# A change to a kernel

A Trainium2 kernel in raw Bass. Each change is traced through the code before it is run; then its result is given, and at the end why.

## The inputs

From the reference program:

~~~python
D_MODEL = 1024
BATCH = 1
SEQ = 256
DEPTH = 2
N_MIXERS = 2
N_A_LAYERS = (DEPTH + 1) // 2
N_B_LAYERS = DEPTH // 2
EPS = 1e-6
D_FF = ((8 * D_MODEL // 3 + 127) // 128) * 128
A_DK = 128
A_DV = 128
A_HEADS = D_MODEL // A_DK
A_CONV = 4
A_CHUNK = 64
B_HD = 64
B_HEADS = D_MODEL // B_HD
B_KV_HEADS = 4
B_WINDOW = 128
B_BLOCK = 128
DEPTH_2 = 1
N_META = 16
CHUNK = 128
META_PAD = (-N_META) % CHUNK
RET_HEADS = 8
RET_DK = 64
RET_DV = 128
RET_QK_W = RET_HEADS * RET_DK
RET_V_W = RET_HEADS * RET_DV
MLA_HEADS = 8
MLA_Q_RANK = 384
MLA_KV_RANK = 256
MLA_NOPE = 64
MLA_ROPE = 32
MLA_DV = 64
MLA_QK = MLA_NOPE + MLA_ROPE
D_FF_2 = ((-(-8 * D_MODEL // 3) + 255) // 256) * 256
ROPE_BASE = 10000.0
RMS_EPS = 1e-6
GN_EPS = 1e-5
SPLIT_SIZES = (RET_QK_W, RET_QK_W, RET_V_W, RET_V_W, MLA_Q_RANK, MLA_KV_RANK, MLA_ROPE, D_MODEL, D_MODEL)
SPLIT_IDX = tuple(int(s) for s in np.cumsum(SPLIT_SIZES)[:-1])
D_IN = int(sum(SPLIT_SIZES))
_drawn_inputs = setup_inputs
def setup_inputs(seed=0):
    out = dict(first_inputs(seed))
    for name, value in second_inputs(seed + 1).items():
        if name != "x":
            out[name + "_2"] = value
    return out
def setup_inputs(seed=0):
    import zlib
    import numpy as np
    out = dict(_drawn_inputs(seed))
    spreads = {}
    factors = {'ffn1_norm': 3.349,
     'ffn2_norm': 4.405,
     'a_out_norm': 4.481,
     'b_sinks': 2.785,
     'norm_mix_w_2': 3.897,
     'ret_gn_w_2': 8.0,
     'mla_q_norm_w_2': 8.0,
     'mla_kv_norm_w_2': 8.0,
     'norm_ffn_w_2': 13.318,
     'b_b_in': 4.777,
     'b_b_out': 4.677}
    for name, (base, spread) in spreads.items():
        noise = np.random.default_rng([zlib.crc32(name.encode()), seed]).standard_normal(out[name].shape)
        drawn = base * np.exp(spread * noise) if base else spread * noise
        out[name] = __import__('jax').numpy.asarray(drawn.astype(out[name].dtype))
    for name, factor in factors.items():
        out[name] = (out[name] * factor).astype(out[name].dtype)
    return out
~~~

## The kernel

This version passes the check below. Parts that the changes do not touch are left out, as marked.

~~~python
from contextlib import ExitStack
import numpy as np
import concourse.bass as bass
from concourse import mybir
F32 = mybir.dt.float32
R32 = mybir.dt.float32r
ALU = mybir.AluOpType
ACT = mybir.ActivationFunctionType
AX = mybir.AxisListType
P = 128
D = 1024
KB = D // P
SEQ = 256
META = 16
TOK = SEQ + META
FF = 2816
HB = FF // P
UNITS = HB // 2
EPS = 1e-6
SLOTS = 4
WIDE = 256
# ... lines 22 to 42 left out
FFN_SPLIT = [6, 6, 5, 5]
# ... lines 44 to 81 left out
VEC_ROWS, VEC_N = {}, 0
# ... lines 83 to 86 left out
    VEC_ROWS[_name] = VEC_N
    VEC_N += _n
CONV_N = 4 * A_QKV // P
NORM_OF = {"F0": "ffn1_norm_0", "A": "mix_norm_0", "F1": "ffn2_norm_0", "F2": "ffn1_norm_1", "B": "mix_norm_1",
# ... lines 91 to 133 left out
def build(nc, dram, out, stages=STAGES):
    ctx = ExitStack()
    with ctx:
        sem_of = {}
        def sem(name):
            if name not in sem_of:
                sem_of[name] = ctx.enter_context(nc.semaphore(name))
            return sem_of[name]
# ... lines 142 to 146 left out
        def place(name, shape, dt=F32, at=None):
            size = 4 * int(np.prod(shape[1:]))
            off = cursor[0] if at is None else at
            if at is None:
                cursor[0] = off + (size + 31) // 32 * 32
            assert off + size <= arena_bytes, (name, off, size)
            top[0] = max(top[0], off + size)
            return nc.alloc_sbuf_tensor_at(name, list(shape), dt, offset=ARENA0 + off)
        BT = 4 * TOK
        raw = place("raw", [P, SLOTS, KB * WIDE])
        whi = place("whi", [P, SLOTS, KB * WIDE], R32)
        wlo = place("wlo", [P, SLOTS, KB * WIDE], R32)
        x = place("x", [P, KB, TOK])
        u_at = cursor[0]
# ... lines 161 to 163 left out
        h2 = place("h2", [P, HB, 2, TOK], R32)
        hhi, hlo = h2[:, :, 0, :], h2[:, :, 1, :]
        std = place("std", [P, TOK])
        rstd = place("rstd", [P, TOK])
        scr_at = cursor[0]
        sq = place("sq", [P, KB, TOK])
        gate_s = place("gate_s", [P, 2, TOK])
# ... lines 171 to 174 left out
        vec = place("vec", [P, VEC_N])
        conv = place("conv", [P, CONV_N])
        eps_t = place("eps_t", [P, 32])
        w_both = eps_t[:, 16:16 + KB]
        kept = {n: place(n, [P, P]) for n in KEPT}
        ident, ones, meanw = kept["ident"], kept["ones"], kept["meanw"]
        m_at = cursor[0]
        ps = ctx.enter_context(nc.psum_tensor("ps", [P, 8, 512], F32))
        slots, first_slot = [], {}
        for st in stages:
            first_slot[st] = len(slots)
            slots += STAGE_SLOTS[st]()
        w_landed = [sem(f"w_landed{i}") for i in range(SLOTS)]
        w_hi = sem("w_hi")
        w_lo = sem("w_lo")
        w_used = sem("w_used")
        PARTS = 4
        MORE = PARTS
        l_half = sem("l_half")
# ... lines 194 to 198 left out
        def load_slot(sp, g, i=None, per=0, dcol=0):
            name, k0, nk, c0, wide = slots[g]
            s = g % SLOTS
            if g == 0 and not per:
                src = dram[name].rearrange("(k p) n -> p k n", p=P)
                for j in range(PARTS):
                    dst = raw[:, 0, part(j)].rearrange("p (k n) -> p k n", k=2)
                    sp.dma_start(dst, src[:, 2 * j:2 * j + 2, bass.ds(c0, wide)]).then_inc(w_landed[j], 16)
                return
            if g < SLOTS and not per:
                sp.wait_ge(w_landed[s], 16)
            if g >= SLOTS or per:
                sp.wait_ge(w_lo, MORE + g - SLOTS + 1 + (per * i if per else 0))
# ... lines 212 to 214 left out
            if g == 1 and not per:
                sp.dma_start(dst[:, 0:nk // 2], src[:, 0:nk // 2]).then_inc(l_half, 16)
                src, dst = src[:, nk // 2:nk], dst[:, nk // 2:nk]
            sp.dma_start(dst, src).then_inc(w_landed[s], 16)
        def round_slot(act, g, i=None, per=0, n=None):
            s, n = g % SLOTS, n or elems(g)
            step = per * i if per else 0
            act.wait_ge(w_landed[s], 16 * (g // SLOTS + (2 if s else 1)) + (16 * (per // SLOTS) * i if per else 0))
            if g >= SLOTS:
                act.wait_ge(w_used, g - SLOTS + 1 + step)
            nc.scalar.activation(whi[:, s, 0:n], raw[:, s, 0:n], ACT.Copy).then_inc(w_hi, 1)
        def rest_slot(dve, g, i=None, per=0, n=None, half=None):
            s, n = g % SLOTS, n or elems(g)
            dve.wait_ge(w_hi, MORE + g + 1 + (per * i if per else 0))
            c = slice(0, n) if half is None else slice(half * n // 2, (half + 1) * n // 2)
            ins = nc.vector.tensor_tensor(wlo[:, s, c], raw[:, s, c], whi[:, s, c].bitcast(F32), ALU.subtract)
            if half != 0:
                ins.then_inc(w_lo, 1)
        class Ahead:
            def __init__(self, eng, split):
                self.eng, self.split, self.done, self.half = eng, split, 0, 0
            def step(self, g):
                if self.done < min(g, len(slots)):
                    self.split(self.eng, self.done, half=self.half)
                    self.done, self.half = self.done + self.half, 1 - self.half
            def to(self, g):
                if self.half:
                    self.step(g)
                while self.done < min(g, len(slots)):
# ... lines 244 to 250 stand in the diff
            c = 0
            for b, o in enumerate(outs):
                m = widths[b] if widths else P
                for k in range(nk):
                    if ready and b == 0 and k % ready[2] == 0:
                        pe.wait_ge(ready[0], ready[1] + k // ready[2] + 1)
# ... lines 257 to 262 stand in the diff
                    hi, lo = rhs[0][:, k_first + k, tok], rhs[1][:, k_first + k, tok]
                    nc.tensor.matmul(o, whi[:, s, w], hi, start=(first and k == 0), stop=False)
                    nc.tensor.matmul(o, whi[:, s, w], lo, start=False, stop=False)
                    ins = nc.tensor.matmul(o, wlo[:, s, w], hi, start=False, stop=(last and k == nk - 1))
                c += m
                if block_done is not None and b == 0:
                    ins.then_inc(block_done, 1)
            ins.then_inc(w_used, 1)
        norm_no = {}
        for st in list(stages) + ["end"]:
            norm_no[st] = len(norm_no)
        tok_of = {st: slice(0, TOK) if st == "R" else slice(META, TOK) for st in STAGES}
        tok_of["end"] = slice(META, TOK)
        QT = slice(META, TOK)
        Q_TILES = [(META, P), (META + P, P)]
        s_x = sem("s_x")
        s_uhi = sem("s_uhi")
        s_ulo = sem("s_ulo")
        s_sq = sem("s_sq")
        s_sq2 = sem("s_sq2")
        s_both = sem("s_both")
        s_fold = sem("s_fold")
        s_sum = sem("s_sum")
        s_std = sem("s_std")
        s_rstd = sem("s_rstd")
        SUM_BANK = 7
        no_split = ("N", "end")
        in_two = ("F0", "A", "B", "N", "R", "end")
        def sums_to(st, through=False):
            return sum(2 if q in in_two else 1 for q in norm_no if norm_no[q] < norm_no[st] + through)
        def folds_to(st):
            return sum(3 if q in in_two else 4 for q in norm_no if norm_no[q] < norm_no[st])
# ... lines 295 to 299 left out
        def scaled_high(act, st, c):
            tok, w0 = tok_of[st], VEC_ROWS[NORM_OF[st if st in NORM_OF else "end"]]
            act.wait_ge(s_x, 4 * norm_no[st] + c + 1)
# ... lines 303 to 307 left out
        def sq_count(st):
            return 4 * (norm_no[st] - (norm_no[st] > norm_no["R"]))
        def squares_of(st):
            return sq2 if st == "R" else sq
        def only_squares(act, st, c):
            tok, n = tok_of[st], 4 * norm_no[st] + c
            if n >= 4:
                act.wait_ge(s_sum, sums_to(st))
            nc.scalar.activation(sq[:, 2 * c:2 * c + 2, tok], x[:, 2 * c:2 * c + 2, tok], ACT.Square).then_inc(s_sq, 1)
        def low_part(dve, st, c):
            tok, w0 = tok_of[st], VEC_ROWS[NORM_OF[st]]
# ... lines 319 to 324 left out
        def fold_squares(pool, st):
            tok, n, sq = tok_of[st], folds_to(st), squares_of(st)
            pairs = (1, 2) if st in in_two else (1, 2, 3)
            for i, c in enumerate(pairs):
                if st == "R":
                    pool.wait_ge(s_sq2, c + 1)
                else:
                    pool.wait_ge(s_sq, sq_count(st) + c + 1)
                if i:
                    pool.wait_ge(s_fold, n + i)
                nc.gpsimd.tensor_tensor(sq[:, 0:2, tok], sq[:, 0:2, tok], sq[:, 2 * c:2 * c + 2, tok],
                                        ALU.add).then_inc(s_fold, 1)
            pool.wait_ge(s_fold, n + len(pairs))
            nc.gpsimd.tensor_tensor(sq[:, 0, tok], sq[:, 0, tok], sq[:, 1, tok], ALU.add).then_inc(s_fold, 1)
        def add_squares(pe, st, last):
            tok, n, sq, two = tok_of[st], folds_to(st), squares_of(st), st in in_two
            bank = SUM_BANK - (st == "R")
            if last:
                if st == "R":
                    pe.wait_ge(s_sq2, 4)
                else:
                    pe.wait_ge(s_sq, sq_count(st) + 4)
            else:
                pe.wait_ge(s_fold, n + (3 if two else 4))
            for k in (6, 7) if last else (0,):
                ins = nc.tensor.matmul(ps[:, bank, tok], ones[:, :], sq[:, k, tok], start=not last, stop=(k == 7 or not two))
            ins.then_inc(s_sum, 1)
# ... lines 352 to 371 left out
        def stage_opening(pe, st, first, second, between=None):
# ... lines 373 to 393 left out
            pe.wait_ge(s_x, 4 * norm_no["N" if st == "R" else st] + 4)
# ... lines 395 to 400 left out
        def sums(pe, st):
            add_squares(pe, st, False)
            if st in in_two:
                add_squares(pe, st, True)
        def root(act, st):
            tok = tok_of[st]
            act.wait_ge(s_sum, sums_to(st, True))
            if norm_no[st]:
                act.wait_ge(s_rstd, norm_no[st])
            nc.scalar.activation(std[:, tok], ps[:, SUM_BANK, tok], ACT.Sqrt, scale=1.0 / D,
                                 bias=eps_t[:, 0:1]).then_inc(s_std, 1)
        def reciprocal_root(dve, st):
            tok = tok_of[st]
            dve.wait_ge(s_std, norm_no[st] + 1)
            nc.vector.reciprocal(rstd[:, tok], std[:, tok]).then_inc(s_rstd, 1)
        def over_pair(ap, shape):
            return ap.unsqueeze(1).broadcast_to(shape)
# ... lines 418 to 424 stand in the diff
        s_add = sem("s_add")
        s_low = sem("s_low")
        s_hid = sem("s_hid")
        s_hhi = sem("s_hhi")
        s_h = sem("s_h")
        ffn_no = {}
        for st in stages:
            if st[0] == "F":
                ffn_no[st] = len(ffn_no)
        def halves(bank):
            return ps[:, bank, :].rearrange("p (a t) -> p a t", a=2)
        def glu_banks(u):
            return 4 * (u % 2)
        def glu_products(pe, st, u, i=None, between=None):
            g, tok, b0 = first_slot[st] + 2 * u, tok_of[st], glu_banks(u)
            per = 4 if i is not None else 0
            if u >= 1 or i is not None:
                pe.wait_ge(s_up, UNITS * ffn_no[st] + u + (2 * i if i is not None else 0))
# ... lines 443 to 447 left out
        def glu_silu(act, st, u, i=None):
            n, k, k4 = UNITS * ffn_no[st] + u, (2 * i if i is not None else 0), (4 * i if i is not None else 0)
            g, tok, b0 = first_slot[st] + 2 * u, tok_of[st], glu_banks(u)
# ... lines 451 to 453 left out
            nc.scalar.activation(gate_s[:, :, tok], ps[:, b0:b0 + 2, SEQ:], ACT.Copy).then_inc(s_low, 1)
# ... lines 455 to 457 left out
            nc.scalar.activation(gate_a[:, :, tok], gate_s[:, :, tok], ACT.Silu).then_inc(s_act, 1)
            act.wait_ge(w_used, g + 2 + k4)
            nc.scalar.activation(up_s[:, :, tok], ps[:, b0 + 2:b0 + 4, SEQ:], ACT.Copy).then_inc(s_low, 1)
        def glu_hidden(dve, st, u, i=None):
            tok, b0 = tok_of[st], glu_banks(u)
# ... lines 463 to 465 left out
            add = (2 * UNITS + 4) * ffn_no[st] + 2 * u + 2 * k
            dve.wait_ge(s_low, 2 * (n + k) + 1)
            nc.vector.tensor_tensor(gate_s[:, :, tok], ps[:, b0:b0 + 2, 0:SEQ], gate_s[:, :, tok], ALU.add).then_inc(s_add, 1)
            dve.wait_ge(s_add, add + 1)
            nc.vector.tensor_tensor(gate_s[:, :, tok], gate_s[:, :, tok], r, ALU.mult).then_inc(s_gate, 1)
            dve.wait_ge(s_low, 2 * (n + k) + 2)
            nc.vector.tensor_tensor(up_s[:, :, tok], ps[:, b0 + 2:b0 + 4, 0:SEQ], up_s[:, :, tok], ALU.add).then_inc(s_up, 1)
            dve.wait_ge(s_up, n + 2 + k)
            nc.vector.tensor_tensor(up_s[:, :, tok], up_s[:, :, tok], r, ALU.mult).then_inc(s_add, 1)
            dve.wait_ge(s_add, add + 2)
# ... lines 476 to 481 left out
            nc.vector.tensor_tensor(hlo[:, blocks, tok], hid[:, :, tok], hhi[:, blocks, tok].bitcast(F32),
                                    ALU.subtract).then_inc(s_h, 1)
        def out_g0(st, n_pair):
            return first_slot[st] + len(STAGE_SLOTS[st]()) - 4 * n_pair
        def out_banks(c, st=None):
            if st == "A":
                return (4, 0, 4, 2)[c]
            return (5, 2)[c % 2] if st == "B" else 4 - 2 * (c % 2)
        def split_by(st, n_pair, c):
            return out_g0(st, n_pair) + (n_pair * (c + 1) + 2 if n_pair > 1 else 4 if c < 2 else 6)
        def out_update(dve, st, nxt, c, n_pair, scale):
            g, tok, b0 = out_g0(st, n_pair) + n_pair * c, QT, out_banks(c, st)
            if st != "F4" or c < 3:
                dve.wait_ge(w_used, g + n_pair)
            if st == "B":
                for b in range(2):
                    k = 2 * c + b
                    w = VEC_ROWS["b_b_out"] + k
                    ins = nc.vector.scalar_tensor_tensor(x[:, k, tok], ps[:, b0 + b, tok], vec[:, w:w + 1],
                                                         x[:, k, tok], ALU.add, ALU.add)
                ins.then_inc(s_x, 1)
                return
# ... lines 504 to 518 stand in the diff
                dve.wait_ge(s_add, (2 * UNITS + 4) * ffn_no[st] + 2 * UNITS + c + 1)
                nc.vector.scalar_tensor_tensor(xs, ps[:, b0:b0 + 2, 0:SEQ], scale, xs, ALU.mult, ALU.add).then_inc(s_x, 1)
                return
            nc.vector.scalar_tensor_tensor(xs, ps[:, b0:b0 + 2, tok], scale, xs, ALU.mult, ALU.add).then_inc(s_x, 1)
        def next_of(st):
            n = list(stages) + ["end"]
            return n[n.index(st) + 1]
        def ffn_load(sp, st):
            g0 = first_slot[st]
            for g in range(g0, g0 + 2 if g0 >= SLOTS else g0 + 6):
                load_slot(sp, g)
            lo = 0 if g0 >= SLOTS else 1
            with sp.Fori(lo, UNITS // 2) as i:
                for j in range(4):
                    load_slot(sp, g0 + 2 + j, i, per=4, dcol=2 * WIDE)
            with sp.Fori(0, 2) as i:
                for j in range(8):
                    load_slot(sp, g0 + 2 * UNITS + j, i, per=8, dcol=2 * WIDE)
        def ffn_act(act, st, ahead):
            g0, nxt = first_slot[st], next_of(st)
# ... lines 539 to 548 left out
        def both_squares(act, c):
            w0 = VEC_ROWS[NORM_OF["N"]]
            act.wait_ge(s_x, 4 * norm_no["N"] + c + 1)
# ... lines 552 to 558 left out
            for k in (2 * c, 2 * c + 1):
                ins = nc.scalar.activation(sq2[:, k, QT], x[:, k, QT], ACT.Square, scale=vec[:, w0 + k:w0 + k + 1])
# ... lines 561 to 566 left out
            ins.then_inc(s_ulo, 1)
        def meta_split(dve):
            f, r = [VEC_ROWS[NORM_OF[st]] for st in ("N", "R")]
            nc.vector.tensor_tensor(w_both, vec[:, f:f + KB], vec[:, r:r + KB], ALU.mult).then_inc(s_both, 1)
            t, hi, lo = sq2[:, :, 0:META], uhi[:, :, 0:META], ulo[:, :, 0:META]
            w = vec[:, r:r + KB].unsqueeze(2).broadcast_to([P, KB, META])
            nc.vector.tensor_tensor(t, x[:, :, 0:META], w, ALU.mult).then_inc(s_both, 1)
            dve.wait_ge(s_both, 2)
            nc.vector.tensor_copy(hi, t).then_inc(s_both, 1)
            dve.wait_ge(s_both, 3)
            nc.vector.tensor_tensor(lo, t, hi.bitcast(F32), ALU.subtract).then_inc(s_both, 1)
# ... lines 578 to 587 stand in the diff
                ins = nc.scalar.activation(y[:, k, QT], x[:, k, QT], ACT.Copy, scale=vec[:, w0 + k:w0 + k + 1])
            ins.then_inc(s_yw, 1)
        def out_act(act, st, nxt, n_pair, ahead):
            for c in range(4):
                ahead.to(split_by(st, n_pair, c))
                if nxt == "end":
                    end_squares(act, c)
                elif nxt == "N":
                    both_squares(act, c)
                else:
                    squares(act, nxt, c)
        def ffn_dve(dve, st, ahead):
            g0, nxt = first_slot[st], next_of(st)
            ahead.to(g0 + 4)
            reciprocal_root(dve, st)
            dve.wait_ge(s_rstd, norm_no[st] + 1)
            glu_hidden(dve, st, 0)
            with dve.Fori(0, UNITS // 2) as i:
# ... lines 606 to 613 left out
        def out_dve(dve, st, nxt, n_pair, scale, ahead):
            for c in range(4):
                if st not in ("B", "R"):
                    ahead.to(split_by(st, n_pair, c))
                out_update(dve, st, nxt, c, n_pair, scale)
                ahead.to(split_by(st, n_pair, c))
                if nxt == "N":
                    low_of_both(dve, c)
                elif nxt not in no_split:
                    low_part(dve, nxt, c)
        def ffn_pe(pe, st):
            g0, tok, nxt = first_slot[st], tok_of[st], next_of(st)
            if st == stages[0]:
                first_blocks(pe)
                sums(pe, st)
            else:
                rest = stage_opening(pe, st, (g0, [halves(b) for b in range(2)]), (g0 + 1, [halves(2 + b) for b in range(2)]))
                rest().then_inc(w_used, 1)
                sums(pe, st)
            with pe.Fori(0, UNITS // 2) as i:
                glu_products(pe, st, 1, i, between=lambda: pe.wait_ge(s_std, norm_no[st] + 1))
# ... lines 635 to 640 stand in the diff
                    k, b0 = 0, out_banks(c)
# ... lines 642 to 649 stand in the diff
            for c in range(4):
                if c >= 2:
                    pe.wait_ge(s_x, 4 * norm_no[nxt] + c - 1)
                k, b0 = 0, out_banks(c)
                for m, n in enumerate(splits):
                    slot_blocks(pe, g0 + len(splits) * c + m, [ps[:, b0 + b, tok] for b in range(2)], rhs, tok=tok,
                                k_first=k, first=(m == 0), last=(m == len(splits) - 1), ready=ready if c == 0 else None)
                    k += n
        y = place("y", [P, KB, TOK], at=scr_at + KB * BT)
        warm = place("warm", [P, 512], at=h_at + 40 * BT)
        std1 = place("std1", [P, TOK], at=h_at + 33 * BT)
# ... lines 661 to 667 stand in the diff
            for c in range(4):
                act.dma_start(x[:, 2 * c:2 * c + 2, :], dram["x"][:, 2 * c:2 * c + 2, :]).then_inc(l_x[c], 16)
        def other_loads(pool):
            for c in range(4):
                pool.wait_ge(l_x[c], 16)
                nc.gpsimd.memset(eps_t[:, 4 + c:5 + c], 0.0).then_inc(s_x, 1)
            for name in KEPT:
                pool.dma_start(kept[name][:, :], dram[name]).then_inc(l_ones, 16)
            pool.dma_start(conv[:, :], dram["vectors"][:, VEC_N:]).then_inc(la_tab, 16)
        def first_pe(pe):
            pe.wait_ge(s_up, 1)
            for i in range(3):
                nc.tensor.matmul(ps[:, 6, :], warm[:, 0:P], warm[:, :], start=True, stop=True)
        def first_dve(dve, ahead):
            nc.vector.memset(eps_t[:, 0:1], EPS)
            nc.vector.memset(eps_t[:, 1:2], GN_EPS)
            nc.vector.memset(eps_t[:, 2:3], 1.0)
# ... lines 685 to 691 left out
            for c in range(2):
                h = slice(c * HALF, (c + 1) * HALF)
                dve.wait_ge(w_hi, PARTS + c + 1)
                nc.vector.tensor_tensor(wlo[:, 1, h], raw[:, 1, h], whi[:, 1, h].bitcast(F32), ALU.subtract).then_inc(w_lo, 1)
            ahead.done = 2
        def first_act(act, ahead):
# ... lines 698 to 700 left out
            for c in range(PARTS):
                act.wait_ge(w_landed[c], 16)
                nc.scalar.activation(whi[:, 0, part(c)], raw[:, 0, part(c)], ACT.Copy).then_inc(w_hi, 1)
                scaled_high(act, stages[0], c)
            for c in range(2):
# ... lines 706 to 710 left out
                nc.scalar.activation(whi[:, 1, h], raw[:, 1, h], ACT.Copy).then_inc(w_hi, 1)
# ... lines 712 to 714 left out
        def both_roots_act(act):
            act.wait_ge(s_both, 6)
            nc.scalar.activation(std[:, :], std[:, :], ACT.Sqrt).then_inc(s_std, 1)
            nc.scalar.activation(std1[:, QT], ps[:, SUM_BANK, QT], ACT.Sqrt, scale=1.0 / D, bias=eps_t[:, 0:1]).then_inc(s_std, 1)
        def both_roots_dve(dve):
            m2 = ps[:, SUM_BANK - 1, :]
            dve.wait_ge(s_sum, sums_to("N", True))
            dve.wait_ge(s_rstd, norm_no["N"])
            nc.vector.tensor_scalar(rstd[:, QT], ps[:, SUM_BANK, QT], EPS / D, EPS * EPS, ALU.mult, ALU.add).then_inc(s_both, 1)
            dve.wait_ge(s_sum, sums_to("R", True))
            dve.wait_ge(s_both, 5)
            nc.vector.tensor_scalar(std[:, 0:META], m2[:, 0:META], 1.0 / D, EPS, ALU.mult, ALU.add)
            nc.vector.scalar_tensor_tensor(std[:, QT], m2[:, QT], 1.0 / D, rstd[:, QT], ALU.mult, ALU.add).then_inc(s_both, 1)
            dve.wait_ge(s_std, norm_no["N"] + 1)
            nc.vector.reciprocal(rstd[:, :], std[:, :]).then_inc(s_rstd, 1)
        def text_root(dve):
            dve.wait_ge(s_std, norm_no["R"] + 1)
            nc.vector.reciprocal(std1[:, QT], std1[:, QT]).then_inc(s_rstd, 1)
        def text_scaled(dve, c):
            w0 = VEC_ROWS[NORM_OF["N"]]
            dve.wait_ge(s_rstd, norm_no["R"] + 1)
            dve.wait_ge(s_sq2, 4)
            for k in (2 * c, 2 * c + 1):
# ... lines 738 to 770 stand in the diff
        a_off = [m_at]
        def small(name, shape, dt=F32):
            size = (4 * int(np.prod(shape[1:])) + 31) // 32 * 32
            t = place(name, shape, dt, at=a_off[0])
            a_off[0] += size
            return t
        if "A" in stages:
            a_tab = {n: small(f"at_{n}", [P, P if n in ("cum", "a_mask") else 64]) for n in TABLES_OF["A"]}
            a_sz = small("a_sz", [P, AH, SEQ])
            a_dec = small("a_dec", [P, 2, 4, P])
            a_pre = place("a_pre", [P, 2, 2, SEQ + 4], at=scr_at + KB * BT)
# ... lines 782 to 827 left out
        sa = {n: sem("sa_" + n) if "A" in stages else None for n in (
# ... lines 829 to 858 left out
        def a_pool(pool):
            for n in TABLES_OF["A"]:
                pool.dma_start(a_tab[n][:, :], dram[n]).then_inc(la_tab, 16)
            pool.wait_ge(s_x, 4 * norm_no["A"] + 4)
            pool.dma_start(a_par[:, 0, :], dram["a_A_log"].broadcast_to([P, AH])).then_inc(la_tab, 16)
            pool.dma_start(a_par[:, 1, :], dram["a_dt_bias"].broadcast_to([P, AH])).then_inc(la_tab, 16)
# ... lines 865 to 879 left out
        def a_pe(pe):
# ... lines 881 to 919 left out
            def turn_y(i):
# ... lines 921 to 928 left out
                if i >= 2:
                    pe.wait_ge(sa["xt"], i - 1)
# ... lines 931 to 972 left out
            for q in range(steps + 1):
                if q < steps:
                    g = q % AG
                    pe.wait_ge(sa["xt"], q + 1)
# ... lines 977 to 1016 left out
            pe.wait_ge(sa["xt"], steps)
# ... lines 1018 to 1048 left out
            gd = g0 + 17
# ... lines 1050 to 1066 left out
            pe.wait_ge(w_lo, MORE + gd + 1)
# ... lines 1068 to 1072 left out
            pe.wait_ge(w_lo, MORE + gd + 2)
# ... lines 1074 to 1077 left out
            for c in range(2, 4):
                pe.wait_ge(w_lo, MORE + gd + c + 1)
                pe.wait_ge(s_x, 4 * norm_no[next_of("A")] + c - 1)
                out_part(c, [0, 1], range(0, KB)).then_inc(w_used, 1)
        def a_act(act, ahead):
# ... lines 1083 to 1089 left out
            def turned(p):
                act.wait_ge(sa["tt"], p)
                bank, n = pair_bank_of(p), 2 * ((p - 1) % 4)
                src = four(bank)
                if p <= 8:
                    for t in range(2):
                        for b in range(2):
                            ins = nc.scalar.activation(a_junk[:, p % 4, 2 * t + b], src[:, 2 * t + b], ACT.Square,
                                                       accum_out=a_ss[:, (p - 1) // 4, t, n + b:n + b + 1])
                    if p <= 4:
                        kt = a_kt[:, :, :].rearrange("p (t h) c -> p t h c", t=2)
                        ins = nc.scalar.activation(kt[:, :, n:n + 2], src.rearrange("p (t b) c -> p t b c", t=2), ACT.Copy)
                else:
                    for t in range(2):
                        for b in range(2):
                            ins = nc.scalar.activation(a_vb[:, AH * t + n + b], src[:, 2 * t + b], ACT.Copy,
                                                       scale=a_sn[:, t, n + b:n + b + 1])
                ins.then_inc(sa["te"], 1)
# ... lines 1108 to 1116 left out
            def inverse_turned(r):
                act.wait_ge(sa["yt"], r + 1)
                g, rows = r % AG, slice(0, P) if r < steps - AG else slice(0, 64)
                nc.scalar.activation(a_X[rows, 4 * g:4 * g + 4], four64((2, 0)[r % 2], rows), ACT.Copy).then_inc(sa["xt"], 1)
# ... lines 1121 to 1290 left out
                    nc.vector.tensor_tensor(a_b[:, :, :], a_G[:, 0:2, :], a_sp[:, :, 0:AH], ALU.add).then_inc(sa["sp"], 1)
# ... lines 1292 to 1362 left out
                nc.vector.tensor_copy(a_S[:, 4 * q:4 * q + 4], four(SCAN_BANK["S", q])).then_inc(sa["scv"], 1)
# ... lines 1364 to 1382 left out
        if "B" in stages:
# ... lines 1384 to 1400 left out
            B_IN = (0, 5, 2)
# ... lines 1402 to 1421 left out
        def b_pe(pe):
# ... lines 1423 to 1477 left out
            gd = g0 + 6
            def out_part(c, blocks, ks):
                b0 = out_banks(c, "B")
# ... lines 1481 to 1525 left out
        def b_act(act, ahead):
# ... lines 1527 to 1531 left out
            w0 = VEC_ROWS["b_b_in"]
# ... lines 1533 to 1540 left out
            for i in range(PAIRS + LAG + 1):
# ... lines 1542 to 1557 left out
                if i < PAIRS:
# ... lines 1559 to 1561 left out
                    for e in range(2):
                        h = 2 * i + e
                        for t in range(2):
                            nc.scalar.activation(b_p[:, i % 3, e, Q_PARTS[t]], b_s[:, i % 2, e, Q_PARTS[t]], ACT.Exp, scale=-1.0,
                                                 bias=b_nm[:, h, t:t + 1], accum_out=b_sum[:, h, t:t + 1])
# ... lines 1567 to 1569 left out
        def b_dve(dve, ahead):
# ... lines 1571 to 1575 left out
            for m in range(3):
# ... lines 1577 to 1581 left out
                b0 = B_IN[m]
# ... lines 1583 to 1712 left out
        M_BANK = (0, 6)
# ... lines 1714 to 1752 left out
        def r_pe(pe):
# ... lines 1754 to 1808 left out
            for m in range(HEAD0):
                if m >= 3:
                    pe.wait_ge(sr["in"], m - 2)
                b0 = in_bank(m)
# ... lines 1813 to 1887 left out
            s, nk = (gu + 1) % SLOTS, 2
# ... lines 1889 to 1947 left out
            def mla_product(c, ks):
                s, b0 = (gm + c) % SLOTS, M_BANK[c % 2]
# ... lines 1950 to 2007 left out
        def r_act(act, ahead):
# ... lines 2009 to 2020 left out
            def high_heads(i):
                act.wait_ge(sr["y"], 2 * i + 2)
                nc.scalar.activation(r_yh[:, i:i + 5:4, QT], r_srg[:, 2 * i:2 * i + 2, QT], ACT.Copy).then_inc(sr["yh"], 1)
# ... lines 2024 to 2028 left out
            for m in range(HEAD0):
                ahead.to(g0 + m + 3)
                if 5 <= m <= 8:
# ... lines 2032 to 2036 left out
                    nc.scalar.activation(r_v[0:META, 2, f].rearrange("p (b c) -> p b c", b=2), ps[0:META, 6:8, 2 * P:3 * P],
                                         ACT.Copy).then_inc(sr["vc"], 1)
# ... lines 2039 to 2042 left out
            nc.scalar.activation(r_csq[:, 3:5, :], r_c[:, 3:5, :], ACT.Square).then_inc(sr["csq"], 1)
            for m in range(HEAD0, IN_R):
# ... lines 2045 to 2047 left out
                if 1 <= h <= RH:
# ... lines 2049 to 2051 left out
                    nc.scalar.activation(r_o[:, y_of(h - 1), 0:SEQ], ps[:, 2, at:at + SEQ], ACT.Copy).then_inc(sr["oc"], 1)
# ... lines 2053 to 2057 left out
                if m == HEAD0 + 4:
                    act.wait_ge(sr["bn"], RH)
                    nc.scalar.activation(r_rs[:, 0:4, :], r_mv[:, 0:4, :, 1], ACT.Sqrt, bias=eps_t[:, 1:2]).then_inc(sr["sdv"], 1)
# ... lines 2061 to 2065 left out
                if h == RH:
                    act.wait_ge(sr["bn"], 2 * RH)
                    nc.scalar.activation(r_rs[:, 4:8, :], r_mv[:, 4:8, :, 1], ACT.Sqrt, bias=eps_t[:, 1:2]).then_inc(sr["sdv"], 1)
                if m == HEAD0 + RH:
                    act.wait_ge(sr["cn"], 2)
                    act.wait_ge(sr["o"], RH)
                    nc.scalar.activation(r_cqh[:, :, QT], r_c[:, 0:3, QT], ACT.Copy).then_inc(sr["ch"], 1)
                    nc.scalar.activation(r_ckh[:, :, tok], r_c[:, 3:5, :], ACT.Copy).then_inc(sr["ch"], 1)
# ... lines 2074 to 2082 left out
                nc.scalar.activation(dst, r_t[:, m % 2, :, QT], ACT.Tanh, scale=0.5).then_inc(sr["act"], 1)
# ... lines 2084 to 2088 left out
            nc.scalar.activation(r_kc[NOPE:MQK, :, :], kr, ACT.Copy).then_inc(sr["kc"], 1)
            act.wait_ge(w_used, gu + 1)
            kv = r_kc[0:NOPE, :, :].rearrange("p (b e) t -> p b e t", e=2)
            nc.scalar.activation(kv[:, :, 1, :], ps[NOPE:P, 0:4, tok], ACT.Copy).then_inc(sr["kc"], 1)
            ahead.to(gr + 2)
            gm = gr + 4
            for h in range(MH + 2):
                if h < MH:
# ... lines 2097 to 2099 left out
                    for t in range(2):
                        ins = nc.scalar.activation(r_p[:, h % 2, t, :], ps[:, t, tok], ACT.Exp, scale=MQK ** -0.5,
                                                   bias=r_st[:, 1, h, t:t + 1], accum_out=r_st[:, 2, h, t:t + 1])
# ... lines 2103 to 2108 left out
                if 1 <= h <= MH:
# ... lines 2110 to 2113 left out
                    nc.scalar.activation(r_pt2[0:META, g % 2, :], ps[0:META, 3, 0:SEQ], ACT.Copy).then_inc(sr["pta"], 1)
                if h >= 3 and h % 2 == 1:
                    pair = (h - 3) // 2
                    act.wait_ge(sr["ov"], pair + 1)
                    nc.scalar.activation(r_oh[:, pair, QT], ps[:, 4 + pair % 2, 0:SEQ], ACT.Copy).then_inc(sr["oh"], 1)
                ahead.to(gr + 2 + (h + 1) // 2 + (h >= 6) + (h == 8))
            go = gm + 4
            for c in range(4):
                ahead.to(go + (1, 2, 2, 3)[c])
                act.wait_ge(sr["ga"], c + 1)
                nc.scalar.activation(r_mh[:, 2 * c:2 * c + 2, QT], r_gm[:, 2 * c:2 * c + 2, QT], ACT.Copy, scale=0.5).then_inc(sr["mh"], 1)
            out_act(act, "R", next_of("R"), 1, ahead)
        def r_dve(dve, ahead):
# ... lines 2127 to 2129 left out
            dve.wait_ge(s_rstd, norm_no["N"] + 1)
# ... lines 2131 to 2136 left out
            def rope(src, rot, cos, sin, dst, tmp, s_done):
# ... lines 2138 to 2141 left out
                nc.vector.tensor_tensor(dst, tmp[0], tmp[1], ALU.add).then_inc(s_done, 1)
# ... lines 2143 to 2181 left out
            def evicted(m):
# ... lines 2183 to 2185 left out
                b0 = in_bank(m)
# ... lines 2187 to 2203 left out
            def gate_of(m):
# ... lines 2205 to 2207 left out
                nc.vector.scalar_tensor_tensor(s2, s2, 1.0, r_t[:, m % 2, :, QT], ALU.add, ALU.mult).then_inc(sr["sg"], 1)
# ... lines 2209 to 2229 left out
            for m in range(HEAD0, IN_R):
# ... lines 2231 to 2235 left out
                if m == 17 or m == 20:
                    half = slice(0, 4) if m == 17 else slice(4, 8)
                    dve.wait_ge(sr["sdv"], 1 + m // 20)
                    nc.vector.reciprocal(r_rs[:, half, :], r_rs[:, half, :]).then_inc(sr["rs"], 1)
# ... lines 2240 to 2263 left out
                if m == 17 or m == 18:
# ... lines 2265 to 2267 left out
                    nc.vector.reciprocal(r_csd[:, i, tm], r_csd[:, i, tm]).then_inc(sr["cl"], 1)
# ... lines 2269 to 2286 left out
            def turned_sum(c):
# ... lines 2288 to 2290 left out
                nc.vector.tensor_tensor(q4, q4, r_rt[c][rr, :, :], ALU.add).then_inc(sr["qr"], 1)
# ... lines 2292 to 2299 left out
            for h in range(MH + 3):
# ... lines 2301 to 2324 left out
                if h < MH:
                    dve.wait_ge(sr["ex"], h + 1)
                    nc.vector.reciprocal(r_st[:, 3, h, 0:2], r_st[:, 2, h, 0:2]).then_inc(sr["rp"], 1)
# ... lines 2328 to 2336 left out
            def gated(c):
                s2 = slice(2 * c, 2 * c + 2)
                dve.wait_ge(w_used, gm + c + 1)
                nc.vector.scalar_tensor_tensor(r_gm[:, s2, QT], r_gm[:, s2, QT], 1.0, ps[:, M_BANK[c % 2]:M_BANK[c % 2] + 2, 0:SEQ],
                                               ALU.add, ALU.mult).then_inc(sr["gm"], 1)
# ... lines 2342 to 2361 left out
        def _(sp):
            for st in stages:
                if st[0] == "F":
                    ffn_load(sp, st)
                elif st in mixer_load:
                    mixer_load[st](sp)
            last_store(sp)
        @block.gpsimd
        def _(pool):
            other_loads(pool)
            for st in stages:
                if st == "R":
                    r_tables(pool)
# ... lines 2375 to 2381 stand in the diff
        def _(act):
            ahead = Ahead(act, round_slot)
            first_loads(act)
            first_act(act, ahead)
            for st in stages:
                if st[0] == "F":
                    ffn_act(act, st, ahead)
                elif st == "N":
                    continue
                else:
                    mixer_act[st](act, ahead)
            last_act(act)
# ... lines 2394 to 2416 left out
def kernel(**inputs):
# ... lines 2418 to 2432 left out
    q = arrays["w_uq_2"].reshape(Q_RANK, MH, MQK)
    half = NOPE + ROPE // 2
    arrays["w_uq_2"] = np.concatenate([q, q[:, :, half:], q[:, :, NOPE:half]], 2).reshape(Q_RANK, MH * P)
    for name in ("final_norm", "norm_mix_w_2", "norm_ffn_w_2", "norm_final_w_2", "ret_gn_w_2", "mla_q_norm_w_2",
                 "mla_kv_norm_w_2", "a_out_norm", "b_b_in", "b_b_out"):
        vectors[name] = columns(f(name))
    arrays["vectors"] = np.concatenate([vectors[name] for name in VEC_ROWS] + [vectors["a_w_conv"]], 1)
    for name in ("a_A_log", "a_dt_bias", "b_sinks", "ret_decay_fwd_2", "ret_decay_bwd_2"):
        arrays[name] = f(name).reshape(1, -1)
    arrays.update(constants())
    arrays = {k: np.ascontiguousarray(v) for k, v in arrays.items()}
# ... lines 2444 to 2450 stand in the diff
~~~

## The check

Each version is built for the chip and then run in the instruction-level simulator with its race detector on. The run must end, and the outputs must be finite and agree with the reference within bounds. A version can fail by a data race, a semaphore race, a deadlock, NaN or inf, wrong values, a read of memory that it has not written, or a refusal by the build. The simulator fills memory that was never written with NaN and refuses most reads of bytes that still belong to an earlier tile.

## Change 1, to the kernel above

~~~diff
--- before.py
+++ after.py
@@ -244,7 +244,7 @@
                     self.split(self.eng, self.done)
                     self.done += 1
         def slot_blocks(pe, g, outs, rhs, widths=None, i=None, per=0, k_first=0, first=True, last=True, tok=None,
-                        ready=None, block_done=None):
+                        ready=None, block_done=None, plain=None):
             name, k0, nk, c0, wide = slots[g]
             s = g % SLOTS
             pe.wait_ge(w_lo, MORE + g + 1 + (per * i if per else 0))
@@ -257,6 +257,11 @@
                     w = slice(k * wide + c, k * wide + c + m)
                     if len(rhs) == 1:
                         both = rhs[0][:, k_first + k, :, tok]
+                        if b == plain:
+                            nc.tensor.matmul(o[:, 0], whi[:, s, w], both[:, 0], start=(first and k == 0), stop=False)
+                            nc.tensor.matmul(o[:, 0], whi[:, s, w], both[:, 1], start=False, stop=False)
+                            ins = nc.tensor.matmul(o[:, 0], wlo[:, s, w], both[:, 0], start=False, stop=(last and k == nk - 1))
+                            continue
                         nc.tensor.matmul(o, whi[:, s, w], both, start=(first and k == 0), stop=False)
                         ins = nc.tensor.matmul(o[:, 0], wlo[:, s, w], both[:, 0], start=False, stop=(last and k == nk - 1))
                         continue
@@ -418,7 +423,9 @@
         s_first = sem("s_first")
         s_xh = sem("s_xh")
         s_yw = sem("s_yw")
-        s_yp = sem("s_yp")
+        s_yt = sem("s_yt")
+        s_yf = sem("s_yf")
+        s_yd = sem("s_yd")
         s_gate = sem("s_gate")
         s_act = sem("s_act")
         s_up = sem("s_up")
@@ -504,15 +511,16 @@
             xs = x[:, 2 * c:2 * c + 2, tok]
             if st == "F4" and c == 3:
                 n = (2 * UNITS + 4) * ffn_no[st] + 2 * UNITS + c
-                for b in range(2):
-                    xb = x[:, 2 * c + b, tok]
-                    if b == 0:
-                        dve.wait_ge(s_first, 4)
-                    else:
-                        dve.wait_ge(w_used, g + n_pair)
-                    nc.vector.scalar_tensor_tensor(xb, ps[:, b0 + b, SEQ:], scale, xb, ALU.mult, ALU.add).then_inc(s_add, 1)
-                    dve.wait_ge(s_add, n + b + 1)
-                    nc.vector.scalar_tensor_tensor(xb, ps[:, b0 + b, 0:SEQ], scale, xb, ALU.mult, ALU.add).then_inc((s_xh, s_x)[b], 1)
+                xb = x[:, 6, tok]
+                dve.wait_ge(s_first, 4)
+                nc.vector.scalar_tensor_tensor(xb, ps[:, b0, SEQ:], scale, xb, ALU.mult, ALU.add).then_inc(s_add, 1)
+                dve.wait_ge(s_add, n + 1)
+                nc.vector.scalar_tensor_tensor(xb, ps[:, b0, 0:SEQ], scale, xb, ALU.mult, ALU.add).then_inc(s_xh, 1)
+                dve.wait_ge(w_used, g + n_pair)
+                for t, (t0, size) in enumerate(Q_TILES):
+                    xt = x[:, 7, t0:t0 + size]
+                    nc.vector.scalar_tensor_tensor(xt, ps[:, b0 + 1, t * P:t * P + size], scale, xt, ALU.mult,
+                                                   ALU.add).then_inc(s_x, 1)
                 return
             if st[0] == "F":
                 nc.vector.scalar_tensor_tensor(xs, ps[:, b0:b0 + 2, SEQ:], scale, xs, ALU.mult, ALU.add).then_inc(s_add, 1)
@@ -578,10 +586,13 @@
         def end_squares(act, c):
             w0 = VEC_ROWS[NORM_OF["end"]]
             if c == 3:
+                nc.scalar.activation(eps_t[:, 9:10], eps_t[:, 2:3], ACT.Sqrt)
                 act.wait_ge(s_xh, 1)
-                nc.scalar.activation(sq[:, 6, QT], x[:, 6, QT], ACT.Square)
-                act.wait_ge(s_x, 4 * norm_no["end"] + 4)
-                nc.scalar.activation(sq[:, 7, QT], x[:, 7, QT], ACT.Square).then_inc(s_sq, 1)
+                nc.scalar.activation(sq[:, 6, QT], x[:, 6, QT], ACT.Square).then_inc(s_sq, 1)
+                nc.scalar.activation(y[:, 6, QT], x[:, 6, QT], ACT.Copy, scale=vec[:, w0 + 6:w0 + 7]).then_inc(s_yw, 1)
+                for t, (t0, size) in enumerate(Q_TILES):
+                    act.wait_ge(s_x, 4 * norm_no["end"] + 4 + t)
+                    nc.scalar.activation(sq[:, 7, t0:t0 + size], x[:, 7, t0:t0 + size], ACT.Square).then_inc(s_sq, 1)
                 return
             squares(act, "end", c)
             for k in (2 * c, 2 * c + 1):
@@ -635,6 +646,18 @@
                 glu_products(pe, st, 2, i)
             gd, n0 = g0 + 2 * UNITS, UNITS * ffn_no[st]
             pe.wait_ge(s_up, n0 + UNITS)
+            if st == "F4":
+                for c in range(4):
+                    pe.wait_ge(s_x, 4 * norm_no[nxt] + c - 1)
+                    k, b0 = 0, out_banks(c)
+                    for m, n in enumerate(FFN_SPLIT):
+                        if c == 0:
+                            pe.wait_ge(s_h, n0 + (k + n + 1) // 2)
+                        end = m == len(FFN_SPLIT) - 1
+                        slot_blocks(pe, gd + 4 * c + m, [halves(b0 + b) for b in range(2)], (h2,), tok=tok, k_first=k,
+                                    first=(m == 0), last=end, block_done=s_first if end else None, plain=1 if c == 3 else None)
+                        k += n
+                return
             with pe.Fori(0, 2) as i:
                 for c in range(2):
                     pe.wait_ge(s_x, 4 * norm_no[nxt] + c - 1 + 2 * i)
@@ -642,8 +665,7 @@
                     for m, n in enumerate(FFN_SPLIT):
                         pe.wait_ge(s_h, n0 + (k + n + 1) // 2)
                         slot_blocks(pe, gd + 4 * c + m, [halves(b0 + b) for b in range(2)], (h2,), tok=tok,
-                                    i=i, per=8, k_first=k, first=(m == 0), last=(m == len(FFN_SPLIT) - 1),
-                                    block_done=s_first if st == "F4" and m == len(FFN_SPLIT) - 1 else None)
+                                    i=i, per=8, k_first=k, first=(m == 0), last=(m == len(FFN_SPLIT) - 1))
                         k += n
         def out_pe(pe, st, splits, rhs, ready=None):
             g0, tok, nxt = out_g0(st, len(splits)), QT, next_of(st)
@@ -661,7 +683,10 @@
         l_vec, l_ones, la_tab = sem("l_vec"), sem("l_ones"), sem("la_tab")
         l_x = [sem(f"l_x{c}") for c in range(4)]
         LA = 16 * (len(TABLES_OF["A"]) + 3)
-        s_y = sem("s_y")
+        y_out = place("y_out", [P, 2, D], at=u_at)
+        y_ss = place("y_ss", [P, 4], at=u_at + 4 * 2 * D)
+        diag7 = y[:, 7, 0:P]
+        Y_BANKS = [(0, 1), (6, 7)]
         s_out = sem("s_out")
         def first_loads(act):
             act.dma_start(vec[:, :], dram["vectors"][:, 0:VEC_N]).then_inc(l_vec, 16)
@@ -738,33 +763,64 @@
                 ins = nc.vector.scalar_tensor_tensor(x[:, k, QT], x[:, k, QT], vec[:, w0 + k:w0 + k + 1], std1[:, QT], ALU.mult,
                                                      ALU.mult)
             ins.then_inc(s_x, 1)
+        def last_pool(pool):
+            w7 = VEC_ROWS[NORM_OF["end"]] + 7
+            pool.wait_ge(s_h, UNITS * (ffn_no["F4"] + 1))
+            nc.gpsimd.tensor_tensor(diag7, ident[:, :], vec[:, w7:w7 + 1].broadcast_to([P, P]), ALU.mult)
+            fold_squares(pool, "end")
+            n = folds_to("end") + 3
+            pool.wait_ge(s_sq, sq_count("end") + 4)
+            pool.wait_ge(s_fold, n)
+            nc.gpsimd.tensor_tensor(sq[:, 0, QT], sq[:, 0, QT], sq[:, 6, QT], ALU.add).then_inc(s_fold, 1)
+        def last_pe(pe):
+            def turned(k, t):
+                t0 = Q_TILES[t][0]
+                return nc.tensor.transpose(ps[:, Y_BANKS[k // 4][t], k % 4 * P:k % 4 * P + P], y[:, k, t0:t0 + P], ident[:, :])
+            for c in range(2):
+                pe.wait_ge(s_yw, c + 1)
+                for k in ((0, 1), (2,))[c]:
+                    for t in range(2):
+                        turned(k, t)
+            pe.wait_ge(s_fold, folds_to("end") + 4)
+            for t, (t0, size) in enumerate(Q_TILES):
+                nc.tensor.matmul(ps[:, 4 + t, 0:1], sq[:, 0, t0:t0 + size], ones[:, 0:1], start=True, stop=False)
+            for t, (t0, size) in enumerate(Q_TILES):
+                pe.wait_ge(s_sq, sq_count("end") + 5 + t)
+                ins = nc.tensor.matmul(ps[:, 4 + t, 0:1], sq[:, 7, t0:t0 + size], ones[:, 0:1], start=False, stop=True)
+            ins.then_inc(s_sum, 1)
+            for t in range(2):
+                turned(3, t).then_inc(s_yt, 1)
+            pe.wait_ge(s_yw, 4)
+            for t, (t0, size) in enumerate(Q_TILES):
+                for k in range(4, 7):
+                    turned(k, t)
+                nc.tensor.matmul(ps[:, Y_BANKS[1][t], 3 * P:4 * P], x[:, 7, t0:t0 + size], diag7, start=True,
+                                 stop=True).then_inc(s_yt, 1)
+        def last_act(act):
+            act.wait_ge(s_sum, sums_to("end") + 1)
+            nc.scalar.activation(y_ss[:, 0:2], ps[:, 4:6, 0], ACT.Sqrt, scale=1.0 / D, bias=eps_t[:, 0:1]).then_inc(s_std, 1)
+            act.wait_ge(s_rstd, norm_no["end"] + 1)
+            for hf in range(2):
+                act.wait_ge(s_yt, 2 * hf + 2)
+                nc.scalar.activation(y_out[:, 1, 512 * hf:512 * hf + 512], ps[:, Y_BANKS[hf][1], :], ACT.Copy,
+                                     scale=y_ss[:, 3:4]).then_inc(s_yf, 1)
+            act.wait_ge(s_yf, 2)
+            act.dma_start(out[P:2 * P, 512:1024], y_out[:, 1, 512:1024]).then_inc(s_out, 16)
         def last_dve(dve):
-            reciprocal_root(dve, "end")
+            dve.wait_ge(s_std, norm_no["end"] + 1)
+            nc.vector.reciprocal(y_ss[:, 2:4], y_ss[:, 0:2]).then_inc(s_rstd, 1)
             dve.wait_ge(s_rstd, norm_no["end"] + 1)
-            for c in range(3):
-                dve.wait_ge(s_yw, c + 1)
-                yc = y[:, 2 * c:2 * c + 2, QT]
-                nc.vector.tensor_tensor(yc, yc, over_pair(rstd[:, QT], [P, 2, SEQ]), ALU.mult).then_inc(s_y, 1)
-        def last_pool(pool):
-            w0, yc = VEC_ROWS[NORM_OF["end"]], y[:, 6:8, QT]
-            w = vec[:, w0 + 6:w0 + 8].unsqueeze(2).broadcast_to([P, 2, SEQ])
-            pool.wait_ge(s_xh, 1)
-            pool.wait_ge(s_x, 4 * norm_no["end"] + 4)
-            nc.gpsimd.tensor_tensor(yc, x[:, 6:8, QT], w, ALU.mult).then_inc(s_yp, 1)
-            pool.wait_ge(s_yp, 1)
-            pool.wait_ge(s_rstd, norm_no["end"] + 1)
-            nc.gpsimd.tensor_tensor(yc, yc, over_pair(rstd[:, QT], [P, 2, SEQ]), ALU.mult).then_inc(s_yp, 1)
-        def last_pe(pe):
-            sums(pe, "end")
-        def last_act(act):
-            root(act, "end")
+            for hf in range(2):
+                dve.wait_ge(s_yt, 2 * hf + 1)
+                nc.vector.tensor_scalar(y_out[:, 0, 512 * hf:512 * hf + 512], ps[:, Y_BANKS[hf][0], :], y_ss[:, 2:3], None,
+                                        ALU.mult).then_inc(s_yd, 1)
         def last_store(sp):
-            for c in range(4):
-                if c < 3:
-                    sp.wait_ge(s_y, c + 1)
-                else:
-                    sp.wait_ge(s_yp, 2)
-                sp.dma_start(out[:, 2 * c:2 * c + 2, :], y[:, 2 * c:2 * c + 2, META:]).then_inc(s_out, 16)
+            sp.wait_ge(s_yd, 1)
+            sp.dma_start(out[0:P, 0:512], y_out[:, 0, 0:512]).then_inc(s_out, 16)
+            sp.wait_ge(s_yf, 1)
+            sp.dma_start(out[P:2 * P, 0:512], y_out[:, 1, 0:512]).then_inc(s_out, 16)
+            sp.wait_ge(s_yd, 2)
+            sp.dma_start(out[0:P, 512:1024], y_out[:, 0, 512:1024]).then_inc(s_out, 16)
             sp.wait_ge(s_out, 64)
         mixer_load, mixer_pool, mixer_act, mixer_dve, mixer_pe = {}, {}, {}, {}, {}
         AG = 4
@@ -2375,7 +2431,6 @@
                 fold_squares(pool, st)
                 if st in mixer_pool:
                     mixer_pool[st](pool)
-            fold_squares(pool, "end")
             last_pool(pool)
             pool.wait_ge(l_ones, 48)
         @block.scalar
@@ -2444,7 +2499,7 @@
     nc = bacc.Bacc("TRN2", target_bir_lowering=False, num_devices=1)
     dram = {k: nc.dram_tensor(f"in_{k}", v.shape, mybir.dt.from_np(v.dtype), kind="ExternalInput").ap()
             for k, v in arrays.items()}
-    out = nc.dram_tensor("out_y", (P, KB, SEQ), F32, kind="ExternalOutput").ap()
+    out = nc.dram_tensor("out_y", (SEQ, D), F32, kind="ExternalOutput").ap()
     build(nc, dram, out)
     r = run_bass_kernel_spmd(nc, [{f"in_{k}": v for k, v in arrays.items()}], core_ids=[0])
-    return np.ascontiguousarray(r.results[0]["out_y"].transpose(2, 1, 0).reshape(1, SEQ, D))
+    return np.ascontiguousarray(r.results[0]["out_y"].reshape(1, SEQ, D))
~~~

### Trace

1. The diff, hunk by hunk.
 - `slot_blocks` gains `plain`. For block `b == plain` it issues three matmuls into `o[:, 0]` instead of a double-width one plus one.
 - `s_yp` and `s_y` go; `s_yt`, `s_yf`, `s_yd` come.
 - `out_update`, F4 c=3: block 7 is now updated in two token tiles, each with `s_x` +1.
 - `end_squares`, c=3: a dummy Sqrt into `eps_t[:, 9:10]`, `s_sq` after block 6, `y[:, 6]` with `s_yw`, and two tile squares with `s_sq`.
 - `ffn_pe`, F4: output loop unrolled, with `plain=1` for c=3.
 - New `y_out`, `y_ss` at `u_at`, `diag7` in `y[:, 7]`, `Y_BANKS` 0, 1, 6, 7.
 - New `last_pool`, `last_pe`, `last_act`, `last_dve`, `last_store`; `fold_squares` moves inside `last_pool`; output becomes (SEQ, D).

2. Unrolled F4 loop. The old slot index was `gd + 4*c + m` plus 8 per trip of `i`; now c runs 0..3, so indices are gd+0..gd+15, the same. Over four values the old `s_x` waits `c - 1 + 2 * i` are -1, 0, 1, 2, and the new `c - 1` gives the same. `w_lo` waits `MORE + g + 1` match. Banks from `4 - 2 * (c % 2)` are 4, 2, 4, 2. The dropped `s_h` waits for c>0 are covered by c=0, which ends at n0 + (22+1)//2 = n0+11. `w_used` still gets one increment per slot.

3. `plain` at c=3: b=0 runs normally in bank 2 and its last `ins` increments `s_first`. The four c values give 4, and DVE waits 4. For b=1 `continue` stays within the k loop with `ins` set, so `w_used` lands on the last plain matmul. Sum: whi·hi + whi·lo + wlo·hi, all in columns 0:256 of bank 3. `start` is on k==0 of m==0 only. DVE reads `ps[:, b0 + 1, t * P:t * P + size]`, columns 0:128 and 128:256, all written. Does it miss the upper half? That half held the lo product, now accumulated below. Closed.

4. `s_x` for "end", base 4n: c=0..2 give 4n+3, tile 0 gives 4n+4, tile 1 gives 4n+5. ACT waits `4 * norm_no["end"] + 4 + t`, which matches. No later stage counts from it. While DVE reads bank 2 after `s_first` 4, PE writes bank 3: different banks. Bank 3 is read after `w_used` reaches `g + n_pair`.

5. `s_sq`, base S = `sq_count("end")`: c=0..2 give S+3, block 6 gives S+4, tiles S+5 and S+6. Pool folds on S+2 and S+3, then waits S+4 before reading `sq[:, 6]`; PE waits S+5+t for `sq[:, 7]`. `s_fold`: two pair folds and the single fold give n+3, the new add n+4, and PE waits `folds_to("end") + 4`. The sum in `sq[:, 0]` is blocks 0..5 plus 6; block 7 enters through the second matmul. All eight are counted once.

6. `diag7`. `y` begins at `scr_at + KB * BT`, over `gate_s` and whatever follows; the lines placing the others are left out. Can Pool overwrite live scratch? Pool waits `s_h >= UNITS * (ffn_no["F4"] + 1)`, raised by the DVE subtract `hlo = hid - hhi` of the last unit. That subtract consumes the last `hid`; gate and up work comes before it by `s_low`, `s_act`, `s_add`. Later F4 output work uses `x`, `ps` and `sq`. ACT writes only `y[:, 0:7]`, so nothing overwrites block 7. Its readers find it ready: the write precedes the `s_fold` increments on Pool. Each Q7 core takes its share in order, and the Trainium skill's GPSIMD reference says completion needs all eight cores, so a later instruction's completion implies each core has passed the earlier one. Closed by `pe.wait_ge(s_fold, folds_to("end") + 4)`.

7. `ident` on Pool: its DMA is on `l_ones`, and Pool waits 48 only at the end. Is the read ordered? The PE wait on `l_ones` is in left-out lines, but PE reads `ones` in the very first sums and `ident` in mixer transposes, and `s_h` of F4 hangs on those through `s_sum`, `s_std`, `s_rstd`. `vec` is similarly consumed by ACT in `scaled_high` before any F stage. Ordered transitively, given a PE wait that the passing sums need.

8. `last_pe` banks. The first `turned` follows `s_yw` 1 and, earlier on PE, `s_up` at n0+UNITS. Unit 10 used banks 0..3, unit 9 banks 4..7. The DVE up-add of unit 10 follows its gate add and ACT's `s_low` copies, so banks 0, 1, 6, 7 have no readers left. Banks 4 and 5: DVE read them for c=2 before `s_xh`, which leads to S+4, then `s_fold` n+4. The two groups in 4 and 5 sit in separate banks, so neither `start=True` clears the other's bits while it is open. Transposes sharing a bank need no accumulation, and the Trainium skill's PSUM page says clearing touches bits, not data.

9. Order and shapes. `turned(0..2)` needs `s_yw` 1, 2; `turned(3)` follows 2; `turned(4..6)` follow 4, where c=2 gave 3 and `y[:, 6]` gave 4. Each transpose is [128,128] fp32 to fp32. The last matmul has lhsT `x[:, 7, tile]` and rhs `diag7`, giving token × feature times w7. PE had waited S+6, which follows `s_x` 4n+5, so both tiles of `x[:, 7]` exist. The N=1 matmuls give [128,1] at partition = token. Every 512 columns read later are written: k 0..3 in banks 0, 1; k 4..6 plus 384:512 in banks 6, 7.

10. `s_yt`: 1 is bank 0, 2 bank 1, 3 bank 6, 4 bank 7. DVE waits `2 * hf + 1` (1, 3) and reads banks 0, 6; ACT waits `2 * hf + 2` (2, 4) and reads banks 1, 7. While DVE reads bank 0, PE writes 1, then 6 and 7; while DVE reads 6, PE writes 7. No bank has two engines.

11. `s_sum`: PE adds one; ACT waits `sums_to("end") + 1`. Sqrt reads `ps[:, 4:6, 0]` as [P,2] into `y_ss[:, 0:2]`, `s_std` to n+1, DVE reciprocal into `y_ss[:, 2:4]`, `s_rstd` to n+1, waited on by both users. Scale 1/D with EPS is the old formula. `tensor_scalar` with `None` and one op is legal if the second op defaults; its signature is not printed.

12. `y_out` is 8192 bytes at `u_at`, `y_ss` 16 bytes after it. The u tiles there were last read by F4's gate/up matmuls, long before `s_sum`. The growth overlays the old tiles and does not move `cursor`. `eps_t[:, 9:10]` is clear of columns 4:8 and 16:24, and its source column 2 was set to 1.0 at the start. Net semaphores +1.

13. Stores: SP waits `s_yd` 1, `s_yf` 1, `s_yd` 2; ACT waits `s_yf` 2 before its own DMA. Four DMAs raise `s_out` to 64 and only the full total is waited on, which the Trainium skill's DMA page requires. Feature index is k*128+p, as the old transpose(2,1,0) gave; row is t*128+token.

14. Deadlock: PE finishes the b=0 products of c=3, then `s_first` → DVE → `s_xh` → ACT → S+4 → Pool → PE. No back edge.

15. Every count and bank closes. The riskiest access is Pool's early `diag7` write into shared scratch, closed by `pool.wait_ge(s_h, UNITS * (ffn_no["F4"] + 1))`. Residual doubt lies in left-out scratch placement and in builder signatures. The forecast is a pass.

Verdict before the run: it passes the check (chance of passing: 86 in 100).

### Result

The version passed the check. It also gave the right result on a Trainium2 chip.

## Why change 1 passed

A near version failed with a data race:

~~~text
RaceCondition: Single-core race (core 0)
WRITE(y_69) without proper synchronization with prior op WRITE(gate_s_58) which is Pool instruction #110, but this WRITE is only synchronized with Pool instructions through #109.
Prior Instruction I-1137 :  PL TensorTensor wait:S[s_h]>=55 out=[dt.float32@gate_s_58_set:[[544, 128], [1, 128]]] in=[dt.float32@ident_66_set:[[128, 128], [1, 128]], dt.float32@vec_63_set+79:[[114, 128], [0, 128]]] op=AluOpType.mult 
Current Instruction I-2746 : ACT Activation out=[dt.float32@y_69_set+16:[[2176, 128], [1, 256]]] in=[dt.float32@x_52_set+16:[[2176, 128], [1, 256]], 0, dt.float32@vec_63_set+72:[[114, 128], [1, 1]], 0] func=ActivationFunctionType.Copy 
~~~

From that version to this one:

~~~diff
--- before.py
+++ after.py
@@ -686,6 +686,6 @@
         y_out = place("y_out", [P, 2, D], at=u_at)
         y_ss = place("y_ss", [P, 4], at=u_at + 4 * 2 * D)
-        diag7 = gate_s[:, 0, 0:P]
-        Y_BANKS = [(0, 1), (6, 4)]
+        diag7 = y[:, 7, 0:P]
+        Y_BANKS = [(0, 1), (6, 7)]
         s_out = sem("s_out")
         def first_loads(act):
@@ -784,8 +784,8 @@
             pe.wait_ge(s_fold, folds_to("end") + 4)
             for t, (t0, size) in enumerate(Q_TILES):
-                nc.tensor.matmul(ps[:, SUM_BANK, t:t + 1], sq[:, 0, t0:t0 + size], ones[:, 0:1], start=True, stop=False)
+                nc.tensor.matmul(ps[:, 4 + t, 0:1], sq[:, 0, t0:t0 + size], ones[:, 0:1], start=True, stop=False)
             for t, (t0, size) in enumerate(Q_TILES):
                 pe.wait_ge(s_sq, sq_count("end") + 5 + t)
-                ins = nc.tensor.matmul(ps[:, SUM_BANK, t:t + 1], sq[:, 7, t0:t0 + size], ones[:, 0:1], start=False, stop=True)
+                ins = nc.tensor.matmul(ps[:, 4 + t, 0:1], sq[:, 7, t0:t0 + size], ones[:, 0:1], start=False, stop=True)
             ins.then_inc(s_sum, 1)
             for t in range(2):
@@ -799,5 +799,5 @@
         def last_act(act):
             act.wait_ge(s_sum, sums_to("end") + 1)
-            nc.scalar.activation(y_ss[:, 0:2], ps[:, SUM_BANK, 0:2], ACT.Sqrt, scale=1.0 / D, bias=eps_t[:, 0:1]).then_inc(s_std, 1)
+            nc.scalar.activation(y_ss[:, 0:2], ps[:, 4:6, 0], ACT.Sqrt, scale=1.0 / D, bias=eps_t[:, 0:1]).then_inc(s_std, 1)
             act.wait_ge(s_rstd, norm_no["end"] + 1)
             for hf in range(2):
~~~

The easiest place to break is the buffer for `diag7`. `sq` starts at `scr_at` and takes 8 × 272 × 4 = 8704 bytes, so `gate_s` starts exactly where `y` does, at `scr_at + KB * BT`.

The near version used `diag7 = gate_s[:, 0, 0:P]`, the same bytes as `y[:, 0, 0:P]`. Pool I-1137 writes it after `s_h` 55. ACT I-2746 writes `y[:, 0]` from column 16, so columns 16 to 127 overlap. ACT is ordered there only behind Pool instructions through #109, and this write is #110; the message names this pair. The rule that two unordered writes to the same bytes are a race comes from the message; the overlap comes from the code.

This version has `diag7 = y[:, 7, 0:P]`. ACT writes only blocks 0 to 6 of `y`, so no ACT write of `y` meets it. PE reads it after `s_fold` reaches `folds_to("end") + 4`, which Pool increments later.

The near version also opened both sum groups in `SUM_BANK`. By the PSUM page, the `start=True` for t=1 clears the bits of column 0, so the later `start=False` matmul would overwrite tile 0's partial sum (not run to that point). `ps[:, 4 + t, 0:1]` gives each group its own bank.

The trace in hindsight. The forecast was right. Step 6 decided it with "ACT writes only `y[:, 0:7]`, so nothing overwrites block 7", and step 8 closed the second risk with the separate banks 4 and 5.

Step 15 is false where it calls the `diag7` write "closed by `pool.wait_ge(s_h, ...)`". The near version's I-1137 carries that same wait, `S[s_h]>=55` (11 × 5), and still raced. The wait orders earlier scratch users only; the choice of block 7 keeps out the later ACT writes.

Steps 6, 7 and 12 rested partly on left-out lines: the scratch placement, the wait for `ident`, and the tiles at `u_at`. The simulator pass settles these for its race detector and settles the `None` operand doubt of step 11. The chip run separately shows a right result.

To carry over. When a tail reuses scratch under a second name, compute both byte ranges and check later writers through every alias, since a wait on earlier users does not hold back later ones. When accumulation groups are open together, check that no group's `start=True` falls in another's bank and quadrant.
